# A change to a kernel

A Trainium2 kernel in raw Bass. Each change is traced through the code before it is run; then its result is given, and at the end why.

## The inputs

From the reference program:

~~~python
D_MODEL = 1024
BATCH = 1
SEQ = 512
DEPTH = 1
MEM_LEN = 256
FOX_HEADS = 8
FOX_HEAD_DIM = 64
DSA_HEADS = 8
DSA_HEAD_DIM = 64
IDX_HEADS = 8
IDX_DIM = 64
MEM_HEADS = 4
MEM_HEAD_DIM = 128
BRANCH_WIDTH = 512
N_BRANCHES = 3
D_FF = 2816
ROPE_THETA = 10000.0
Q_BLOCK = 128
TOPK_MAX = 256
EPS = 1e-6
SPLIT_SIZES = (
    BRANCH_WIDTH, BRANCH_WIDTH, BRANCH_WIDTH,
    FOX_HEADS,
    BRANCH_WIDTH, DSA_HEAD_DIM, DSA_HEAD_DIM,
    IDX_HEADS * IDX_DIM, IDX_DIM, IDX_HEADS,
    BRANCH_WIDTH,
    N_BRANCHES * D_MODEL,
)
SPLIT_POINTS = tuple(int(v) for v in np.cumsum(SPLIT_SIZES)[:-1])
D_IN = int(sum(SPLIT_SIZES))
HEAD_DIM = 64
N_HEADS_A = 8
N_KV_A = 2
N_HEADS_B = 8
N_KV_B = 2
WIDTH_A = N_HEADS_A * HEAD_DIM
WIDTH_B = N_HEADS_B * HEAD_DIM
MIX_WIDTH = WIDTH_A + WIDTH_B
WINDOW = 128
GRID_W = 64
D_FF_2 = ((8 * D_MODEL + 3 * 256 - 1) // (3 * 256)) * 256
IN_COLS = (N_HEADS_A + 2 * N_KV_A + N_HEADS_B + 2 * N_KV_B) * HEAD_DIM
def setup_inputs(seed=0):
    out = dict(first_inputs(seed))
    for name, value in second_inputs(seed + 1).items():
        if name != "x":
            out[name + "_2"] = value
    return out
def setup_inputs(seed=0):
    import zlib
    import numpy as np
    out = dict(_drawn_inputs(seed))
    spreads = {}
    factors = {'ffn1_norm': 3.6,
     'mix_norm': 3.261,
     'mem_norm': 8.0,
     'fox_q_norm': 8.0,
     'fox_k_norm': 8.0,
     'dsa_q_norm': 8.0,
     'dsa_k_norm': 8.0,
     'mem_q_norm': 8.0,
     'mem_k_norm': 8.0,
     'ffn2_norm': 5.041,
     'sink_b_2': 64.0,
     'norm_mix_pre_2': 7.77,
     'q_norm_a_2': 8.0,
     'k_norm_a_2': 8.0,
     'group_norm_a_2': 8.0,
     'group_norm_b_2': 8.0,
     'norm_mix_post_2': 8.0,
     'norm_ffn_pre_2': 8.0,
     'norm_ffn_post_2': 8.0}
    for name, (base, spread) in spreads.items():
        noise = np.random.default_rng([zlib.crc32(name.encode()), seed]).standard_normal(out[name].shape)
        drawn = base * np.exp(spread * noise) if base else spread * noise
        out[name] = __import__('jax').numpy.asarray(drawn.astype(out[name].dtype))
    for name, factor in factors.items():
        out[name] = (out[name] * factor).astype(out[name].dtype)
    return out
~~~

## The kernel

This version passes the check below. Parts that the changes do not touch are left out, as marked.

~~~python
from contextlib import ExitStack
import concourse.bass as bass
from concourse import mybir
ALU = mybir.AluOpType
ACT = mybir.ActivationFunctionType
AX = mybir.AxisListType
F32 = mybir.dt.float32
F32R = mybir.dt.float32r
I32 = mybir.dt.int32
P = 128
D = 1024
S = 512
# ... lines 13 to 15 left out
KC = D // P
# ... lines 17 to 33 left out
(G_F1, G_MIX, G_MEM, G_F2, G_PRE2, G_GN, G_POST2, G_FPRE2, G_FPOST2) = range(0, 72, 8)
G_FQ, G_FK, G_DQ, G_DK, G_MQ, G_MK, G_QA, G_KA, G_BF = range(72, 81)
N_GAIN = 82
C_ID, C_ONE, C_BLK, C_ROT, C_CAUSAL, C_UP, C_LOW, C_FREQ, C_SIGN = (
# ... lines 38 to 56 left out
def two_blocks(nc, t, out):
    ctx = ExitStack()
    with ctx:
# ... lines 60 to 67 left out
                n *= s
            return n
        def place(name, shape, dt=F32):
            a = top[0]
            top[0] += (size(shape) + 31) // 32 * 32
            return at(name, shape, a, dt)
        raw = place("raw", [P, RAW, D])
        w_hi = place("w_hi", [P, SPL, D], F32R)
        w_lo = place("w_lo", [P, SPL, D], F32R)
        hT = place("hT", [P, KC, S])
        const = place("const", [P, N_CONST + 2])
        ident_r = place("ident_r", [P, P], F32R)
        masks_r = place("masks_r", [P, 3, P], F32R)
        gain = place("gain", [P, N_GAIN + 2])
        cos1 = place("cos1", [P, S])
        sin1 = place("sin1", [P, S])
        iw_tok = place("iw_tok", [P, TT, HEADS])
        ones_r = place("ones_r", [P, P], F32R)
        zero_r = place("zero_r", [P, P], F32R)
        rowmax = place("rowmax", [P, 2, TT])
# ... lines 88 to 93 stand in the diff
        W = [work[:, i, :] for i in range(10)]
        shift = at("shift", [P, 2, S], work_at + 5 * 2048, F32R)
        den, sink_e, inverse, prob = W[3], W[2], W[4], W[7:10]
        ident = const[:, C_ID:C_ID + P]
        ones = const[:, C_ONE:C_ONE + P]
        blk64 = const[:, C_BLK:C_BLK + P]
        rot = const[:, C_ROT:C_ROT + P]
        base = top[0]
        u_at = base
        u_hi = at("u_hi", [P, KC, S], u_at, F32R)
        u_lo = at("u_lo", [P, KC, S], u_at + 16384, F32R)
        o_at = u_at + 32768
        x_at = o_at + 24576
        s_at = x_at + 24576
        assert s_at + 49152 <= nc.sbuf_usable_end, (s_at + 49152, nc.sbuf_usable_end)
        a_at = o_at
        x_tok = at("x_tok", [P, TT, D], a_at)
        gain_rows = at("gain_rows", [N_GAIN, P], a_at + 16384)
        pos_i = at("pos_i", [P, S], a_at + FT * 4096, I32)
        hid_hi = at("hid_hi", [P, FT, S], a_at, F32R)
# ... lines 114 to 189 left out
        mo = at("mo", [P, KC, S], a_at + 16384)
        out_tok = at("out_tok", [P, 2, D], a_at)
        c_dram = nc.dram_tensor("forget_sums", (2, HEADS, S), F32, kind="Internal").ap()
# ... lines 193 to 206 left out
        n_sq, n_acc, n_std, n_rec, n_t, n_hi, n_lo = (
# ... lines 208 to 233 left out
        def _(sp):
# ... lines 235 to 246 left out
            def panel(u, slot, w, a):
                unit(u, slot, raw_as(slot, KC), cols(w, a))
# ... lines 249 to 254 left out
            def ffn(u0, gate, up, down):
                def four(i):
                    for k in range(4):
                        panel(u0 + 4 * i + k, (u0 + k) % RAW, (gate, up)[k % 2], (2 * i + k // 2) * P)
# ... lines 259 to 281 left out
            with sp.Fori(0, 4) as i:
                for k, (w, a) in enumerate(((w_in, MQ), (kv, 0), (kv, BW), (w_in, IQ))):
                    panel(U_MEM + 4 * i + k, (U_MEM + k) % RAW, w, a + i * P)
            with sp.Fori(0, 4) as i:
                for k, a in enumerate((FQ, FK, FV, DQ)):
                    panel(U_FOX + 4 * i + k, (U_FOX + k) % RAW, w_in, a + i * P)
            with sp.Fori(0, 6) as i:
                for k in range(4):
                    panel(U_GATE + 4 * i + k, (U_GATE + k) % RAW, w_in, GT + (4 * i + k) * P)
            for mp in range(4):
                for place, n in enumerate(BRANCH_ORDER):
                    k = 3 * mp + place
                    slot = (U_BR + k) % RAW
                    unit(U_BR + k, slot, raw_as(slot, 4), cols(t["w_branch"][0, n], mp * 2 * P, 2 * P))
            def w_out(u0, w):
                with sp.Fori(0, 2) as i:
                    for k in range(4):
                        panel(u0 + 4 * i + k, (u0 + k) % RAW, w, (4 * i + k) * P)
# ... lines 300 to 302 left out
            for p in range(12):
                slot = (U_B2 + p) % RAW
                j, ab = p // 2 - 1, p % 2
                if j < 0 or j == 4:
                    panel(U_B2 + p, slot, w2, (KA, KB, VA, VB)[p % 2 + 2 * (j == 4)])
# ... lines 308 to 312 left out
                sp.wait_ge(split_ready, U_WO2 + m - RAW + 1)
                for ab in range(2):
                    for e in range(2):
                        rows = t["w_out_2"][0][512 * ab + 256 * e:512 * ab + 256 * (e + 1), m * P:(m + 1) * P]
                        sp.dma_start(raw_as(slot, KC)[HALVES[e], 4 * ab:4 * ab + 4, :],
                                     rows.rearrange("(j r) n -> r j n", r=HD)).then_inc(raw_loaded[slot], 16)
            ffn(U_GU3, t["w_gate_2"][0], t["w_up_2"][0], t["w_down_2"][0])
            for i in range(TT):
                sp.wait_ge(o_ready_a, i + 1)
                sp.wait_ge(o_ready_b, i + 1)
                sp.dma_start(out[0, i * P:(i + 1) * P, :], out_tok[:, i % 2, :]).then_inc(stored[i % 2], 16)
            for s in stored:
                sp.wait_ge(s, 16 * TT // 2)
        N_F1, N_MIX, N_MEM, N_F2, N_PRE, N_GRP, N_POST, N_FPRE, N_FPOST = range(9)
        SCALED = {N_MIX: 0, N_MEM: 1, N_GRP: 2, N_POST: 3, N_FPOST: 4}
        SPLITS = {N_F1: 0, N_MIX: 1, N_MEM: 2, N_F2: 3, N_PRE: 4, N_GRP: 5, N_FPRE: 6}
        H_PREP, H_MEM, H_FOX, H_DQ, H_B2 = 0, 1, 9, 17, 21
        R_PREP, R_IQ, R_DQ, R_B2 = 0, 2, 6, 10
        RR_PREP, RR_MEM, RR_FOX, RR_B2 = 0, 2, 6, 10
        S_MEM, S_FOX, S_IDX, S_DSA, S_B2 = 0, 12, 24, 29, 35
# ... lines 333 to 338 stand in the diff
            return 0, qt + 1
        def window(qt):
            return max(0, qt - 1), min(TT, qt + 2)
        def whole(qt):
            return 0, TT
        def memory(qt):
            return 0, MT
        def q_blocks(keys, kb):
            q = [i for i in range(TT) if keys(i)[0] <= kb < keys(i)[1]]
            return q[0], q[-1] + 1
        def pair(st, keys, q=None, extra=None, extra_t=None, sinks=None):
            return [{"st": st, "keys": keys, "q": q or (st[f"q{e}h"], st[f"q{e}l"]), "k": (st[f"k{e}h"], st[f"k{e}l"]),
                     "rows": HALVES[e], "den": HALVES[1 - e], "v": slice(e * HD, e * HD + P), "e": e,
                     "extra": extra, "extra_t": extra_t,
                     "sink": sinks + 4 * e if sinks is not None else None} for e in range(2)]
        def group(heads):
            return 1 if heads[0]["den"] is None else 2
        def steps_of(heads):
            steps = []
            n = 0
# ... lines 359 to 413 left out
        SUM_BANK = 4
# ... lines 415 to 482 left out
        def _(pe):
# ... lines 484 to 495 left out
            def panel(u, slot, b, rhs, before=None):
                unit_mm(u, bank[b], rhs[0], rhs[1], per=(slot,), before=before)
            def amid(c0, *steps):
                def before(c):
                    if c == c0:
                        for step in steps:
                            step()
                return before
            U = (u_hi, u_lo)
            def sum_chunk(ni, c, b, n=S, per=KC):
                pe.wait_ge(n_sq, ni * KC + c + 1)
                pe.matmul(bank[b][:, 0:n], ones, W[c % 2][:, 0:n], start=(c % per == 0),
                          stop=(c % per == per - 1)).then_inc(n_acc, 1)
            def sum_total(ni, b):
                pe.wait_ge(n_acc, ni * KC + KC - 1)
                pe.matmul(bank[b][:], ones, W[3], start=True, stop=True).then_inc(n_acc, 1)
            def norm_sum(ni, n=S, groups=1):
                per = KC // groups
                for c in range(KC):
                    sum_chunk(ni, c, c // per, n, per)
            def norm_wait(ni):
                def before(c):
                    pe.wait_ge(n_lo, SPLITS[ni] * KC + c + 1)
                return before
            def ffn(fi, u0, ni):
                def two(it, first):
                    for k in range(2):
                        f = 2 * it + k
                        u = u0 + 4 * it + 2 * k
                        if not first:
# ... lines 526 to 532 stand in the diff
                        panel(u + 1, 1, 2 * k + 1, U)
                two(0, True)
                with pe.Fori(1, FT // 2) as it:
                    two(it, False)
                d0 = u0 + 2 * FT
                def down(j, slot, start, stop):
                    pe.wait_ge(split_ready, d0 + j + 1)
                    pe.wait_ge(f_lo, fi * FT + j + 1)
                    for m in (4, 5, 6, 7, 0, 1, 2, 3):
                        if start and m == 0:
                            pe.wait_ge(f_up, fi * FT + FT)
                        wh = w_hi[:, slot, m * P:(m + 1) * P]
                        wl = w_lo[:, slot, m * P:(m + 1) * P]
                        pe.matmul(bank[m][:], wh, hid_hi[:, j, :], start=start, stop=False)
                        pe.matmul(bank[m][:], wh, hid_lo[:, j, :], start=False, stop=False)
                        last = pe.matmul(bank[m][:], wl, hid_hi[:, j, :], start=False, stop=stop)
                    last.then_inc(unit_done, 1)
                down(0, 0, True, False)
                down(1, 1, False, False)
                with pe.Fori(1, FT // 2 - 1) as it:
# ... lines 553 to 582 left out
            def attend(done, heads, part="all", hooks={}):
                s0, t0, b0, h0 = done[:4]
                steps = steps_of(heads)
                def scores(h, qt):
# ... lines 587 to 595 left out
                    sums = [(job["q"][0][:, q], job["k"][0][:, k], 0, (hi - lo) * P)]
                    if job["extra"]:
                        sums += job["extra"](job["e"], qt, lo, hi)
                    for i, (lhs, rhs, c0, c1) in enumerate(sums):
                        last = pe.matmul(o[:, c0:c1], lhs, rhs, start=i == 0, stop=i == len(sums) - 1)
# ... lines 601 to 677 left out
            ffn(0, U_GU1, N_F1)
            norm_sum(N_MIX)
            for k in range(4):
                pe.wait_ge(n_std, N_MIX + 1)
                panel(U_PREP + k, k % SPL, k, U, norm_wait(N_MIX) if k == 0 else None)
# ... lines 683 to 701 left out
            def mem_head(i, second, first):
                u, h = U_MEM + 4 * i, H_MEM + 2 * i
                panel(u, 0, 2, U)
                def sum_q():
                    if second:
                        pe.wait_ge(h_std, h - 1)
                    head_sum(h, 6, W[0], ones)
                def km_hook(c):
                    if first:
                        norm_wait(N_MEM)(c)
# ... lines 712 to 714 left out
                def sum_k():
                    if second:
                        pe.wait_ge(h_std, h)
                    head_sum(h + 1, 7, W[2], ones, MEM)
                unit_mm(u + 2, bank[4], m_hi, m_lo, n=MEM, per=(0,), before=amid(6, sum_k))
# ... lines 720 to 725 left out
                panel(u + 3, 1, 5, U, amid(3, v))
# ... lines 727 to 737 left out
            def fox_pair(i, second):
# ... lines 739 to 742 left out
                panel(u, 0, 2, U)
# ... lines 744 to 747 left out
                panel(u + 1, 1, 3, U, amid(3, sum_q))
# ... lines 749 to 752 left out
                panel(u + 2, 0, 4, U, amid(3, sum_k))
# ... lines 754 to 759 left out
                panel(u + 3, 1, 5, U, amid(3, v))
# ... lines 761 to 768 left out
            def gates(i, first, hooks=(None,) * 4):
                for k in range(4):
                    if not first:
                        pe.wait_ge(g_sig, 4 * i + k - 3)
                    panel(U_GATE + 4 * i + k, k % SPL, 2 + k, U, hooks[k])
# ... lines 774 to 794 left out
            with pe.Fori(2, 6) as i:
                gates(i, False, (None, amid(3, lambda: head_sum(H_DQ + i - 2, 6, W[4], blk64)), None, None))
# ... lines 797 to 828 left out
            def w_out(u0, rhs, r0, before=None, later=None):
                for i in range(2):
                    for k in range(4):
# ... lines 832 to 834 left out
                        panel(u0 + m, k % SPL, k, rhs, before if m == 0 else later(m) if later else None)
# ... lines 836 to 838 left out
            ffn(1, U_GU2, N_F2)
            def mixer_in():
                u = U_B2
                def sum_a(j):
                    if j:
                        pe.wait_ge(h_std, H_B2 + j)
                    head_sum(H_B2 + j, 6, W[7 + 2 * (j % 2)], blk64)
                def turn_b(j):
                    pe.wait_ge(r_raw, RR_B2 + j + 1)
                    if j:
                        pe.wait_ge(r_out, R_B2 + 2 * j - 1)
                    rotate(0, raw_b[:, j % 2, :])
                def turn_a(j):
                    pe.wait_ge(h_out, H_B2 + j + 1)
                    if j:
                        pe.wait_ge(r_out, R_B2 + 2 * j)
                    rotate(7, raw_a[:, j % 3, :])
                def first_key(c):
                    if c == 0:
                        pe.wait_ge(f_out, KC + 3)
                    norm_wait(N_PRE)(c)
                panel(u, 0, 2, U, first_key)
                panel(u + 1, 1, 3, U)
# ... lines 862 to 868 stand in the diff
                    j = p // 2 - 1
                    at_c = {}
                    if p == 4:
                        at_c = {2: lambda: turn_a(0), 4: lambda: sum_a(1), 5: lambda: turn_b(1)}
                    elif p % 2 == 0:
                        at_c = {2: lambda: turn_b(j), 4: lambda: sum_a(j)}
                    else:
                        at_c = {6: lambda: turn_a(j)}
                    if p == 11:
                        at_c[5] = lambda: (pe.wait_ge(r_out, R_B2 + 9), attend(A_B2, b2_heads, part="first"))
                        at_c[7] = lambda: (pe.wait_ge(h_std, H_B2 + 5), values(VR_B2, 6, W[0]))
                    return lambda c: at_c[c]() if c in at_c else None
                for p in range(4, 12):
                    j = (p - 4) // 2
                    if p % 2 == 0:
                        pe.wait_ge(qa_raw, j + 1)
                    else:
                        pe.wait_ge(r_raw, RR_B2 + j + 1)
                    panel(u + p, p % SPL, 2 + p % 4, U, hooks(p))
                attend(A_B2, b2_heads, part="rest", hooks={
# ... lines 889 to 891 left out
            norm_sum(N_GRP, groups=2)
            pe.wait_ge(n_std, N_GRP + 2)
            w_out(U_WO2, U, 8, norm_wait(N_GRP), lambda m: amid(4, lambda: sum_chunk(N_POST, m - 1, SUM_BANK)))
            sum_chunk(N_POST, KC - 1, SUM_BANK)
            pe.wait_ge(n_std, N_POST + 2)
            ffn(2, U_GU3, N_FPRE)
            norm_sum(N_FPOST)
            pe.wait_ge(n_std, N_FPOST + 2)
            pe.wait_ge(x_ready, 3 * KC)
            for i in range(TT):
                if i >= 2:
                    pe.wait_ge(o_ready_a, i - 1)
                    pe.wait_ge(o_ready_b, i - 1)
                for half in range(2):
                    for c in range(4):
                        last = pe.transpose(bank[2 * (i % 2) + half][:, c * P:(c + 1) * P],
                                            hT[:, 4 * half + c, i * P:(i + 1) * P], ident)
                    last.then_inc(ot_done, 1)
        @block.scalar
# ... lines 911 to 922 stand in the diff
                    act.activation(W[2 + g][:, 0:n], bank[b + g][:, 0:n], ACT.Sqrt, scale=groups / D, bias=EPS).then_inc(n_std, 1)
            def norm_hi(ni, dst, n=S):
# ... lines 925 to 938 stand in the diff
                    act.wait_ge(f_gate, fi * FT + f + 1)
                    if not first:
                        act.wait_ge(f_prod, fi * FT + f - 1)
                    act.activation(W[6 + k], W[k], ACT.Silu).then_inc(f_silu, 1)
                def high(f, k):
                    act.wait_ge(f_prod, fi * FT + f + 1)
                    act.activation(hid_hi[:, f, :], W[8 + k], ACT.Copy).then_inc(f_hi, 1)
                def two(it, first):
                    for k in range(2):
                        f = 2 * it + k
                        silu(f, k, first)
                        high(f, k)
                two(0, True)
                with act.Fori(1, FT // 2) as it:
                    two(it, False)
            def head_square(i, u, b, sq, rw, n=S):
                act.wait_ge(unit_done, u + 1)
                act.activation(sq[:, 0:n], bank[b][:, 0:n], ACT.Square).then_inc(h_sq, 1)
                copy(rw[:, 0:n], bank[b][:, 0:n], h_raw)
            def head_std(i, b, sq, width, n=S):
                act.wait_ge(h_sum, i + 1)
                act.activation(sq[:, 0:n], bank[b][:, 0:n], ACT.Sqrt, scale=1.0 / width, bias=EPS).then_inc(h_std, 1)
# ... lines 961 to 966 left out
            def attend(done, heads, put, hooks={}):
                s0, t0, b0, h0, g0 = done
# ... lines 969 to 987 left out
                def output(h):
# ... lines 989 to 992 left out
                    if h % size == 0 and not (isinstance(g0, int) and g0 + h == 0):
                        act.wait_ge(a_rec, g0 + h // size)
# ... lines 995 to 1016 left out
            act.dma_start(x_tok[:], t["x"][0].rearrange("(i p) d -> p i d", p=P)).then_inc(ld_x, 16)
            act.dma_start(const[:, 0:N_CONST], t["const"]).then_inc(ld_const, 16)
            act.wait_ge(gain_zero, 1)
            for row, name in ((G_F1, "ffn1_norm"), (G_MIX, "mix_norm"), (G_MEM, "mem_norm"), (G_F2, "ffn2_norm"),
                              (G_PRE2, "norm_mix_pre_2"), (G_POST2, "norm_mix_post_2"),
                              (G_FPRE2, "norm_ffn_pre_2"), (G_FPOST2, "norm_ffn_post_2")):
                act.dma_start(gain_rows[row:row + KC, :], t[name][0].rearrange("(c p) -> c p", p=P)).then_inc(ld_gain, 16)
            for k, name in enumerate(("group_norm_a_2", "group_norm_b_2")):
                for e in range(2):
                    act.dma_start(gain_rows[G_GN + 4 * k:G_GN + 4 * k + 4, HALVES[e]],
                                  t[name][0, 256 * e:256 * (e + 1)].rearrange("(c p) -> c p", p=HD)).then_inc(ld_gain, 16)
            for row, name in ((G_FQ, "fox_q_norm"), (G_FK, "fox_k_norm"), (G_DQ, "dsa_q_norm"), (G_DK, "dsa_k_norm"),
                              (G_QA, "q_norm_a_2"), (G_KA, "k_norm_a_2")):
                for h in range(2):
                    act.dma_start(gain_rows[row:row + 1, h * HD:(h + 1) * HD], t[name]).then_inc(ld_gain, 16)
            act.dma_start(gain_rows[G_MQ:G_MQ + 1, :], t["mem_q_norm"]).then_inc(ld_gain, 16)
            act.dma_start(gain_rows[G_MK:G_MK + 1, :], t["mem_k_norm"]).then_inc(ld_gain, 16)
            act.dma_start(gain_rows[G_BF:G_BF + 1, 0:HEADS], t["b_forget"]).then_inc(ld_gain, 16)
            act.dma_start(pos_i[:], t["positions"].to_broadcast([P, S])).then_inc(ld_pos, 16)
            act.dma_start(sink[:], t["sink_b_2"].to_broadcast([P, HEADS])).then_inc(ld_sink, 16)
# ... lines 1037 to 1043 stand in the diff
            act.activation(cos1[:], W[1], ACT.Sin).then_inc(trig_a, 1)
            def f_here(fi):
                return lambda c: act.wait_ge(f_out, fi * KC + c + 1)
            squares(N_MIX, hT, f_here(0))
            act.dma_start(m_tok[:], t["mem"][0].rearrange("(i p) d -> p i d", p=P)).then_inc(ld_mem, 16)
            norm_std(N_MIX)
            norm_hi(N_MIX, u_hi)
            act.wait_ge(n_lo, (N_MIX + 1) * KC)
            act.wait_ge(unit_done, U_PREP + 1)
            copy(W[7][0:HD], bank[0][0:HD, :], r_raw)
            raw_copy(U_PREP + 1, 1, W[2])
            head_square(H_PREP, U_PREP + 2, 2, W[0], W[1])
            value_copy(U_PREP + 3, 3, dvT[:])
            head_std(H_PREP, 4, W[0], HD)
            act.wait_ge(iw_t, 1)
            act.activation(iw_tok[:], bank[5][:, 0:TT * HD].rearrange("p (i n) -> p i n", i=TT)[:, :, 32:32 + HEADS],
                           ACT.Copy, scale=float(HEADS ** -0.5 * HD ** -0.5)).then_inc(iw_ready, 1)
            act.wait_ge(fg, 3)
            act.activation(W[9][0:HEADS], W[9][0:HEADS], ACT.Exp).then_inc(fg_a, 1)
            act.wait_ge(fg_a, 1)
# ... lines 1064 to 1118 left out
            with act.Fori(0, 2) as i:
                for k, st in enumerate((fst, fst2)):
                    for e in range(2):
                        r = HALVES[1 - e].start
                        sums = c_dram[:, bass.ds(4 * i + 2 * k + e, 1), :].rearrange("a b n -> a (b n)")
                        act.dma_start(st[f"q{e}h"][r:r + 2, :].bitcast(F32), sums).then_inc(ld_c, 16)
                        act.dma_start(st[f"k{e}h"][r + 2:r + 4, :].bitcast(F32), sums).then_inc(ld_c, 16)
# ... lines 1126 to 1145 left out
            with act.Fori(2, 6) as i:
                act.wait_ge(h_out, H_DQ + i - 2)
                act.activation(W[4], dq[:, bass.ds(i - 2, 1), :].rearrange("p a n -> p (a n)"), ACT.Square).then_inc(h_sq, 1)
# ... lines 1149 to 1168 left out
            gained_hi(N_F2, G_F2, lambda c: act.wait_ge(res, c + 1))
            ffn(1)
            gained_hi(N_PRE, G_PRE2, f_here(1), b=5)
            act.dma_start(tab2[:], t["rope2"]).then_inc(ld_tab, 16)
            def mixer_in():
                def square_a(j):
# ... lines 1175 to 1177 left out
                    act.activation(W[7 + 2 * (j % 2)], raw_a[:, j % 3, :], ACT.Square).then_inc(h_sq, 1)
# ... lines 1179 to 1216 left out
            squares(N_POST, mo, lambda c: act.wait_ge(res, KC + c + 1))
            norm_std(N_POST, b=SUM_BANK)
            gained_hi(N_FPRE, G_FPRE2, lambda c: act.wait_ge(x_ready, KC + c + 1))
# ... lines 1220 to 1228 left out
        def _(dve):
            def norm_recip(std_no, n=S, groups=1):
                for g in range(groups):
                    dve.wait_ge(n_std, std_no + g + 1)
                    dve.reciprocal(W[2 + g][:, 0:n], W[2 + g][:, 0:n]).then_inc(n_rec, 1)
            def norm_split(ni, std_no, src, g0, hi, lo, n=S, groups=1):
                norm_recip(std_no, n, groups)
                per = KC // groups
                def low(c):
                    dve.wait_ge(n_hi, SPLITS[ni] * KC + c + 1)
                    dve.tensor_tensor(lo[:, c, :], W[4 + c % 2][:, 0:n], hi[:, c, :].bitcast(F32),
                                      ALU.subtract).then_inc(n_lo, 1)
                dve.wait_ge(n_rec, std_no + groups)
                for c in range(KC):
                    if c >= 2:
                        dve.wait_ge(n_lo, SPLITS[ni] * KC + c - 1)
                    dve.scalar_tensor_tensor(out=W[4 + c % 2][:, 0:n], in0=src[:, c, :], scalar=gain[:, g0 + c:g0 + c + 1],
                                             in1=W[2 + c // per][:, 0:n], op0=ALU.mult, op1=ALU.mult).then_inc(n_t, 1)
                    if c:
                        low(c - 1)
                low(KC - 1)
            def gained_low(ni, g0, c):
# ... lines 1251 to 1264 stand in the diff
                    for k in range(2):
                        f = 2 * it + k
                        u = u0 + 4 * it + 2 * k
                        if not first:
                            dve.wait_ge(f_lo, fi * FT + f - 1)
                        dve.wait_ge(unit_done, u + 1)
                        dve.tensor_tensor(W[k], bank[2 * k][:], W[2], ALU.mult).then_inc(f_gate, 1)
                        dve.wait_ge(unit_done, u + 2)
                        dve.tensor_tensor(W[4 + k], bank[2 * k + 1][:], W[2], ALU.mult).then_inc(f_up, 1)
                        dve.wait_ge(f_up, fi * FT + f + 1)
                        dve.wait_ge(f_silu, fi * FT + f + 1)
                        dve.tensor_tensor(W[8 + k], W[6 + k], W[4 + k], ALU.mult).then_inc(f_prod, 1)
                        dve.wait_ge(f_hi, fi * FT + f + 1)
                        dve.tensor_tensor(hid_lo[:, f, :], W[8 + k], hid_hi[:, f, :].bitcast(F32),
                                          ALU.subtract).then_inc(f_lo, 1)
                two(0, True)
                with dve.Fori(1, FT // 2) as it:
                    two(it, False)
                if between:
# ... lines 1284 to 1290 left out
            def half_residual(m):
                dve.scalar_tensor_tensor(out=hT[:, m, :], in0=bank[m][:], scalar=0.5, in1=hT[:, m, :],
                                         op0=ALU.mult, op1=ALU.add).then_inc(f_out, 1)
# ... lines 1294 to 1299 left out
            def rope(j, src, b, cos, sin, tmp, dst_):
# ... lines 1301 to 1309 left out
                dve.tensor_tensor(dst_, dst_, tmp, ALU.add).then_inc(r_out, 1)
# ... lines 1311 to 1313 left out
            def attend(done, heads, put, part="all", hooks={}, lows=True):
                s0, t0, b0, h0, g0 = done
# ... lines 1316 to 1345 left out
                def output(g):
                    last = (g + 1) * group(heads) - 1
                    dve.wait_ge(a_o, h0 + last + 1)
                    if last in sunk:
                        k = sunk.index(last) // 2 + 1
                        dve.wait_ge(a_e, t0 + max(x[3] for x in steps if x[0] == last) + 1)
                        dve.tensor_tensor(den, den, sink_e, ALU.add).then_inc(a_den, 1)
                        dve.wait_ge(a_den, k)
                    if g:
                        dve.wait_ge(a_out, g0 + g)
                    dve.reciprocal(inverse, den).then_inc(a_rec, 1)
                    dve.wait_ge(a_rec, g0 + g + 1)
# ... lines 1358 to 1403 left out
            def norm_add(ni, std_no, src, g0, x0, also=None):
                norm_recip(std_no)
                dve.wait_ge(n_rec, std_no + 1)
                def add(c):
                    dve.wait_ge(n_t, SCALED[ni] * KC + c + 1)
                    dve.tensor_tensor(hT[:, c, :], hT[:, c, :], W[4 + c % 2], ALU.add).then_inc(x_ready, 1)
                for c in range(KC):
                    if c >= 2:
                        dve.wait_ge(x_ready, x0 + c - 1)
                    dve.scalar_tensor_tensor(out=W[4 + c % 2], in0=src[:, c, :], scalar=gain[:, g0 + c:g0 + c + 1],
                                             in1=W[2], op0=ALU.mult, op1=ALU.mult).then_inc(n_t, 1)
                    if c:
                        add(c - 1)
                    if c >= 2 and also:
                        also(c - 2)
                add(KC - 1)
                if also:
                    also(KC - 2)
                    also(KC - 1)
            dve.memset(gain_rows[:], 0.0).then_inc(gain_zero, 1)
            for c in range(KC):
                dve.wait_ge(xt_done, c + 1)
                dve.tensor_copy(hT[:, c, :], bank[c][:]).then_inc(x_ready, 1)
            dve.wait_ge(gain_t, 1)
            dve.tensor_copy(gain[:, 0:N_GAIN], bank[1][:, 0:N_GAIN]).then_inc(const_r, 1)
            dve.wait_ge(const_r, 1)
            for g, scale in ((G_FQ, HD ** -0.5), (G_DQ, HD ** -0.5), (G_QA, HD ** -0.5), (G_MQ, P ** -0.5)):
                last = dve.tensor_scalar(gain[:, g:g + 1], bank[1][:, g:g + 1], float(scale), None, ALU.mult)
            last.then_inc(gain_ready, 1)
# ... lines 1433 to 1438 stand in the diff
            dve.memset(zero_r[:].bitcast(F32), 0.0)
            dve.tensor_copy(masks_r[:], const[:, C_CAUSAL:C_CAUSAL + 3 * P].rearrange("p (m n) -> p m n", m=3))
            def angles():
                step = [0]
                def link(ins):
                    step[0] += 1
                    ins.then_inc(trig, 1)
                    dve.wait_ge(trig, step[0])
                ROUND = 12582912.0
                PI = 3.1415925
                TWO_PI = (6.28125, 0.0019350051879882812, 3.0199159819567e-07)
                a, n, m = W[3], W[4], W[5]
                dve.wait_ge(ld_pos, 16)
                link(dve.tensor_copy(a, pos_i[:]))
                link(dve.tensor_scalar(a, a, const[:, C_FREQ:C_FREQ + 1], None, ALU.mult))
                link(dve.tensor_scalar(n, a, 1.0 / 6.283185307179586, ROUND, ALU.mult, ALU.add))
                link(dve.tensor_scalar(n, n, ROUND, None, ALU.subtract))
                link(dve.tensor_scalar(m, a, 1.0 / 6.283185307179586, 0.25, ALU.mult, ALU.add))
                link(dve.tensor_scalar(m, m, ROUND, None, ALU.add))
                link(dve.tensor_scalar(m, m, ROUND, None, ALU.subtract))
                for dst_, turns, quarter in ((W[0], n, 0.0), (W[1], m, 1.5707963267948966)):
                    src = a
                    for part in TWO_PI:
                        link(dve.scalar_tensor_tensor(out=dst_, in0=turns, scalar=-part, in1=src,
                                                      op0=ALU.mult, op1=ALU.add))
                        src = dst_
                    link(dve.tensor_scalar(dst_, dst_, quarter, PI, ALU.add, ALU.min))
# ... lines 1466 to 1469 left out
            ffn(0, U_GU1, N_F1, N_F1, half_residual, angles)
            norm_split(N_MIX, N_MIX, hT, G_MIX, u_hi, u_lo)
# ... lines 1472 to 1474 left out
            dve.tensor_scalar(z, W[7][0:HEADS], gain[0:HEADS, G_BF:G_BF + 1], None, ALU.add).then_inc(fg, 1)
# ... lines 1476 to 1484 left out
            dve.tensor_tensor_scan(e, W[6][0:HEADS], z, 0.0, ALU.mult, ALU.add).then_inc(fg, 1)
# ... lines 1486 to 1529 left out
            def index_pair(i, first):
                for k in range(6):
# ... lines 1532 to 1537 left out
                    else:
                        dve.wait_ge(ix_acc, 6 * i + k - 2)
                        dve.scalar_tensor_tensor(out=sc, in0=W[k % 3][:, 0:n], scalar=weight, in1=sc,
                                                 op0=ALU.mult, op1=ALU.add).then_inc(ix_acc, 1)
# ... lines 1542 to 1545 left out
            for qt in range(1, TT):
                d = score[:, qt, qt * P:(qt + 1) * P]
                dve.tensor_tensor(d, d, const[:, C_CAUSAL:C_CAUSAL + P], ALU.add).then_inc(tk_rep, 1)
# ... lines 1549 to 1580 left out
            for place, n in enumerate(BRANCH_ORDER):
                c = slice(4 * n, 4 * n + 4)
                dve.wait_ge(o_split_hi, place + 1)
                dve.tensor_tensor(o_lo[:, c, :], oT[:, c, :], o_hi[:, c, :].bitcast(F32), ALU.subtract).then_inc(o_split, 1)
            def mixed(mp, first):
                if not first:
                    dve.wait_ge(b_lo, 2 * mp)
                for place, n in enumerate(BRANCH_ORDER):
                    dve.wait_ge(unit_done, U_BR + 3 * mp + place + 1)
                    for half in range(2):
                        dve.tensor_tensor(W[3 * half + n], bank[2 * n + half][:], sig[:, KC * n + 2 * mp + half, :],
                                          ALU.mult).then_inc(b_mul, 1)
                for half in range(2):
                    dve.wait_ge(b_mul, 6 * mp + 5 + half)
                    dve.tensor_tensor(W[3 * half], W[3 * half], W[3 * half + 1], ALU.add).then_inc(b_add, 1)
                for half in range(2):
                    dve.wait_ge(b_add, 4 * mp + 1 + half)
                    dve.tensor_tensor(W[3 * half], W[3 * half], W[3 * half + 2], ALU.add).then_inc(b_add, 1)
                for half in range(2):
                    dve.wait_ge(b_hi, 2 * mp + half + 1)
                    dve.tensor_tensor(mix_lo[:, 2 * mp + half, :], W[3 * half], mix_hi[:, 2 * mp + half, :].bitcast(F32),
                                      ALU.subtract).then_inc(b_lo, 1)
            mixed(0, True)
            with dve.Fori(1, 4) as mp:
                mixed(mp, False)
# ... lines 1606 to 1628 stand in the diff
                    dve.wait_ge(unit_done, U_B2 + 2 * j + 1)
                    if j >= 3:
                        dve.wait_ge(s_lo, S_B2 + 2 * (j - 3) + 2)
                    dve.tensor_tensor(raw_a[:, j % 3, :], bank[2 + 2 * (j % 2)][:], r_all, ALU.mult).then_inc(qa_raw, 1)
                def raw_v_of(e):
                    dve.wait_ge(unit_done, U_B2 + 10 + e + 1)
                    dve.tensor_tensor(W[e], bank[4 + e][:], r_all, ALU.mult).then_inc(v_raw, 1)
                def norm_a(j):
                    head_norm(H_B2 + j, W[7 + 2 * (j % 2)], raw_a[:, j % 3, :], G_KA if j == 0 else G_QA)
                def turn_a(j):
                    x = raw_a[:, j % 3, :]
                    rope(R_B2 + 2 * j + 1, x, 7, tab2[:, 0, :], tab2[:, 1, :], turn_tmp[:], x)
                def turn_b(j):
                    x = raw_b[:, j % 2, :]
                    rope(R_B2 + 2 * j, x, 0, tab2[:, 2, :], tab2[:, 3, :], turn_tmp[:], x)
                def low_a(j):
                    s = S_B2 + (LAST_A if j == 4 else 2 * j + 1)
                    if j == 0:
                        halves_low(s, (ast["k0l"], ast["k1l"]), raw_a[:, 0, :], (ast["k0h"], ast["k1h"]))
                    else:
# ... lines 1649 to 1667 left out
                turn_b(0)
# ... lines 1669 to 1671 left out
                for j in range(1, 5):
                    norm_a(j)
                    if j < 4:
                        raw_a_of(j + 1)
                    else:
                        raw_v_of(0)
                    turn_b(j)
                    low_a(j - 1)
                    dve.wait_ge(h_out, H_B2 + j + 1)
                    if j < 4:
                        turn_a(j)
                        low_b(j)
                def put(r, g):
                    return o2T[r, (g % 2) * 4 + g // 2, :]
                attend(A_B2, b2_heads, put, part="first")
                attend(A_B2, b2_heads, put, part="rest", lows=False, hooks={
                    0: lambda: value_low(S_B2 + V_A, ast, 6), 1: lambda: raw_v_of(1), 2: lambda: turn_a(4),
                    3: lambda: (low_b(4), low_a(4)), 5: lambda: value_low(S_B2 + V_B, bst, 5)})
            mixer_in()
            norm_split(N_GRP, N_GRP, o2T, G_GN, u_hi, u_lo, groups=2)
# ... lines 1692 to 1698 stand in the diff
            norm_add(N_FPOST, N_FPOST + 1, fT, G_FPOST2, 2 * KC)
            for i in range(TT):
                dve.wait_ge(ot_done, 2 * i + 1)
                if i >= 2:
                    dve.wait_ge(stored[i % 2], 16 * (i // 2))
                dve.tensor_copy(out_tok[:, i % 2, 0:512], bank[2 * (i % 2)][:]).then_inc(o_ready_a, 1)
def constants():
    import numpy as np
    c = np.zeros((P, N_CONST), np.float32)
    i = np.arange(P)
    c[:, C_ID:C_ID + P] = np.eye(P)
    c[:, C_ONE:C_ONE + P] = 1.0
    c[:, C_BLK:C_BLK + P] = i[:, None] // HD == i[None, :] // HD
    c[i, C_ROT + (i ^ 32)] = 1.0
    c[:, C_CAUSAL:C_CAUSAL + P] = np.where(i[None, :] > i[:, None], NEG, 0.0)
    c[:, C_UP:C_UP + P] = np.where(i[None, :] > i[:, None], NEG, 0.0)
    c[:, C_LOW:C_LOW + P] = np.where(i[None, :] < i[:, None], NEG, 0.0)
    pairs = np.arange(0, HD, 2, dtype=np.float32) / np.float32(HD)
    freq = np.power(np.float32(10000.0), -pairs).astype(np.float32)
# ... lines 1718 to 1751 left out
~~~

## The check

Each version is built for the chip and then run in the instruction-level simulator with its race detector on. The run must end, and the outputs must be finite and agree with the reference within bounds. A version can fail by a data race, a semaphore race, a deadlock, NaN or inf, wrong values, a read of memory that it has not written, or a refusal by the build. The simulator fills memory that was never written with NaN and refuses most reads of bytes that still belong to an earlier tile.

## Change 1, to the kernel above

~~~diff
--- before.py
+++ after.py
@@ -88,6 +88,7 @@
         negmax = place("negmax", [P, 2, TT])
         sink = place("sink", [P, HEADS])
         best8 = place("best8", [P, TT, 8])
+        root_one = place("root_one", [P, 8])
         top[0] = (top[0] + 63) // 64 * 64
         work_at = top[0]
         work = place("work", [P, 10, S])
@@ -333,6 +334,8 @@
         VR_PREP, VR_MEM, VR_FOX, VR_B2 = 0, 1, 5, 9
         VT_MEM, VT_FOX, VT_DSA, VT_B2 = 0, 4, 8, 9
         A_MEM, A_FOX, A_DSA, A_B2 = (0, 0, 0, 0, 0), (16, 8, 8, 4, 4), (48, 40, 40, 12, 8), (80, 72, 72, 20, 12)
+        def square_of(ni, c):
+            return W[(0, 1, 4, 5, 6, 7, 8, 9)[c] if ni == N_PRE else c % 2]
         def done_before(base, per, i):
             return tuple(a + b * i for a, b in zip(base, per))
         def causal(qt):
@@ -526,7 +529,7 @@
                             pe.wait_ge(f_gate, fi * FT + f - 1)
                         hook = None
                         if first:
-                            hook = amid(2, lambda: sum_total(ni, SUM_BANK)) if k else norm_wait(ni)
+                            hook = amid(7 if ni == N_F1 else 1, lambda: sum_total(ni, SUM_BANK)) if k else norm_wait(ni)
                         panel(u, 0, 2 * k, U, hook)
                         if not first:
                             pe.wait_ge(f_up, fi * FT + f - 1)
@@ -862,7 +865,7 @@
                 def sums():
                     pe.wait_ge(f_out, KC + 6)
                     sum_total(N_PRE, 5)
-                panel(u + 2, 0, 4, U, amid(2, sums, lambda: turn_b(0)))
+                panel(u + 2, 0, 4, U, lambda c: sums() if c == 0 else turn_b(0) if c == 3 else None)
                 pe.wait_ge(n_std, N_PRE + 1)
                 panel(u + 3, 1, 5, U, amid(1, lambda: sum_a(0)))
                 def hooks(p):
@@ -911,12 +914,15 @@
         def _(act):
             def copy(out_, in_, s, **kw):
                 act.activation(out_, in_, ACT.Copy, **kw).then_inc(s, 1)
+            def load_root():
+                act.activation(root_one[:, 0:1], ones[:, 0:1], ACT.Sqrt)
             def squares(ni, src, ready, n=S):
                 for c in range(KC):
                     ready(c)
                     if ni * KC + c >= 2:
                         act.wait_ge(n_acc, ni * KC + c - 1)
                     act.activation(W[c % 2][:, 0:n], src[:, c, :], ACT.Square).then_inc(n_sq, 1)
+                load_root()
             def norm_std(ni, n=S, groups=1, b=0):
                 act.wait_ge(n_acc, ni * KC + KC)
                 for g in range(groups):
@@ -925,14 +931,20 @@
                 for c in range(KC):
                     act.wait_ge(n_t, SCALED[ni] * KC + c + 1)
                     act.activation(dst[:, c, :], W[4 + c % 2][:, 0:n], ACT.Copy).then_inc(n_hi, 1)
-            def gained_hi(ni, g0, ready, b=SUM_BANK):
+            def gained_hi(ni, g0, ready, b=SUM_BANK, eager=True):
+                def square(c):
+                    if c >= 2 and ni != N_PRE:
+                        act.wait_ge(n_acc, ni * KC + max(1, c - 2))
+                    act.activation(square_of(ni, c), hT[:, c, :], ACT.Square).then_inc(n_sq, 1)
                 for c in range(KC):
                     ready(c)
                     act.activation(u_hi[:, c, :], hT[:, c, :], ACT.Identity, scale=gain[:, g0 + c:g0 + c + 1]).then_inc(n_hi, 1)
-                for c in range(KC):
-                    if c >= 2:
-                        act.wait_ge(n_acc, ni * KC + max(1, c - 2))
-                    act.activation(W[c % 2], hT[:, c, :], ACT.Square).then_inc(n_sq, 1)
+                    if eager:
+                        square(c)
+                if not eager:
+                    for c in range(KC):
+                        square(c)
+                load_root()
                 norm_std(ni, b=b)
             def ffn(fi):
                 def silu(f, k, first):
@@ -1037,7 +1049,7 @@
             def x_here(c):
                 act.wait_ge(x_ready, c + 1)
             act.wait_ge(gain_ready, 1)
-            gained_hi(N_F1, G_F1, x_here)
+            gained_hi(N_F1, G_F1, x_here, eager=False)
             ffn(0)
             act.wait_ge(trig, N_ANGLE)
             act.activation(sin1[:], W[0], ACT.Sin).then_inc(trig_a, 1)
@@ -1251,14 +1263,14 @@
                 dve.wait_ge(n_hi, SPLITS[ni] * KC + c + 1)
                 dve.scalar_tensor_tensor(out=u_lo[:, c, :], in0=hT[:, c, :], scalar=gain[:, g0 + c:g0 + c + 1],
                                          in1=u_hi[:, c, :].bitcast(F32), op0=ALU.mult, op1=ALU.subtract).then_inc(n_lo, 1)
-            def add_squares(ni):
-                for c in range(1, KC):
-                    dve.wait_ge(n_sq, ni * KC + c + 1)
-                    if c > 1:
-                        dve.wait_ge(n_acc, ni * KC + c - 1)
-                    dve.tensor_tensor(W[3], W[0] if c == 1 else W[3], W[c % 2], ALU.add).then_inc(n_acc, 1)
+            def add_square(ni, c):
+                if c == 0:
+                    return
+                dve.wait_ge(n_sq, ni * KC + c + 1)
+                if c > 1:
+                    dve.wait_ge(n_acc, ni * KC + c - 1)
+                dve.tensor_tensor(W[3], square_of(ni, 0) if c == 1 else W[3], square_of(ni, c), ALU.add).then_inc(n_acc, 1)
             def ffn(fi, u0, ni, std_no, finish, between=None):
-                add_squares(ni)
                 norm_recip(std_no)
                 dve.wait_ge(n_rec, std_no + 1)
                 def two(it, first):
@@ -1433,6 +1445,8 @@
             dve.wait_ge(gain_ready, 1)
             for c in range(KC):
                 gained_low(N_F1, G_F1, c)
+            for c in range(KC):
+                add_square(N_F1, c)
             dve.wait_ge(ld_const, 16)
             dve.tensor_copy(ident_r[:], ident)
             dve.tensor_copy(ones_r[:], ones)
@@ -1606,23 +1620,27 @@
             for m in range(KC):
                 dve.wait_ge(unit_done, U_WO + m + 1)
                 dve.tensor_tensor(hT[:, m, :], bank[m % 4][:], hT[:, m, :], ALU.add).then_inc(res, 1)
+                if m:
+                    add_square(N_F2, m - 1)
                 if 1 <= m <= 4:
                     gained_low(N_F2, G_F2, m - 1)
             for c in range(4, KC):
                 gained_low(N_F2, G_F2, c)
+            add_square(N_F2, KC - 1)
             def residual_and_low(m):
                 half_residual(m)
                 if m:
                     gained_low(N_PRE, G_PRE2, m - 1)
             ffn(1, U_GU2, N_F2, N_F2, residual_and_low)
             gained_low(N_PRE, G_PRE2, KC - 1)
+            for c in range(KC):
+                add_square(N_PRE, c)
             value_ones(ast)
             value_ones(bst)
             empty_halves(ast, ("kh", "kl"))
             empty_halves(bst, ("kh", "kl"))
             def mixer_in():
                 r_all = W[2]
-                add_squares(N_PRE)
                 norm_recip(N_PRE)
                 dve.wait_ge(n_rec, N_PRE + 1)
                 def raw_a_of(j):
@@ -1692,7 +1710,7 @@
             for m in range(KC):
                 dve.wait_ge(unit_done, U_WO2 + m + 1)
                 dve.tensor_copy(mo[:, m, :], bank[m % 4][:]).then_inc(res, 1)
-            norm_add(N_POST, N_POST + 1, mo, G_POST2, KC, lambda c: gained_low(N_FPRE, G_FPRE2, c))
+            norm_add(N_POST, N_POST + 1, mo, G_POST2, KC, lambda c: (gained_low(N_FPRE, G_FPRE2, c), add_square(N_FPRE, c)))
             def to_fT(m):
                 dve.tensor_copy(fT[:, m, :], bank[m][:]).then_inc(f_out, 1)
             ffn(2, U_GU3, N_FPRE, N_FPRE + 1, to_fT)
~~~

### Trace

1. Hunks in order.
 - `root_one`, [P, 8] F32, is placed before the 64-byte alignment of `top`.
 - `square_of(ni, c)` names `W[0,1,4..9]` for N_PRE and `W[c % 2]` otherwise.
 - PE `ffn`: `sum_total` into bank 4 moves from chunk 2 to chunk 7 for N_F1 and to chunk 1 for the others.
 - PE `mixer_in`: `sums` (bank 5) moves to chunk 0 and `turn_b(0)` to chunk 3.
 - ACT: `load_root` (Sqrt of `ones[:, 0:1]`) is added after the squares.
 - ACT `gained_hi`: squares are interleaved with the hi copies unless `eager=False`, which only N_F1 uses. N_PRE loses its `n_acc` waits.
 - DVE: `add_squares` becomes `add_square`, called before `ffn` or `mixer_in` at four places (N_F1, N_F2, N_PRE, N_FPRE). It touches W[3], `n_sq` and `n_acc`.

2. Space. `root_one` takes 32 bytes and the alignment can turn that into 0 or 64. RAW, SPL and N_CONST are in left-out lines, so the total cannot be formed exactly. With RAW=4, SPL=2 and about 900 constant columns, the sum before alignment is 60640 bytes, which aligned to 60672; with the new 32 bytes it is 60672 already. On that estimate the base does not move: 60672 + 20480 + 131072 = 212224, against about 212992 usable by the Trainium skill's SBUF page. Nothing printed shows an overflow.

3. `load_root` operands: SBUF F32 in and out, one column, legal for ScalarE. Are the ones loaded before the first read? ACT first reaches it in `gained_hi(N_F1...)`, behind `act.wait_ge(gain_ready, 1)`. That comes from DVE after `gain_t`, which is a PE transpose. The PE transposes use `ident`, a part of the same `const` DMA, so the PE must have seen `ld_const`; its wait is in left-out lines. The read follows the load through that chain. `C_ONE` is set to 1.0, so the result is finite and unread.

4. Are repeated writes of `root_one` an unordered overwrite? `load_root` has no increment. Each call is followed by the Sqrt of `norm_std`, which increments `n_std`; ScalarE's queue is strict FIFO by the Trainium skill. FIFO alone is not taken as completion: DVE waits `n_std`, forms the reciprocal, and ACT later waits on products of it (`f_gate` in an ffn, `n_t` in `norm_hi`). An engine-attached increment on the later ACT instruction comes after the earlier ones in the one pipeline; the code itself publishes `zero_r` and `masks_r` with no increment of their own. The calls are far apart behind such chains, so this does not look like a race.

5. N_F1 counts. ACT does all hi copies, then squares: square 2 waits `n_acc >= 1`, square 7 waits 5. DVE runs `gained_low` 0..7 (needing only `n_hi`), then adds. Add 1 waits `n_sq >= 2` and raises `n_acc` to 1; add 2 waits `n_sq >= 3` and `n_acc >= 1`; add 7 ends at 7. PE waits 7 at chunk 7 of the third panel and makes 8. No add depends on the PE. `norm_std` then sees 8, and DVE's `norm_recip` follows. The chain closes.

6. Does a square overwrite one still needed? Square c goes to `W[c % 2]`, last read by add c-2, whose count is c-2; for c=2 the reader is add 1. `max(1, c - 2)` is exactly that. Both W[0] at c=2 and W[1] at c=3 need only add 1.

7. N_F2 (base 24), eager. DVE m=0: `res`=1. m=1: `res`=2, add_square(0) returns, low(0) waits hi 0, which needs `res >= 1`. m=2: add 1 waits `n_sq >= 26`; ACT has done hi0, sq0, hi1, sq1 with `res` 2. m=3: add 2 needs sq2, which needs `n_acc >= 25`, met by add 1. m=7: add 6 needs sq6, which needs 28, met by add 4. Then low 4..7, and hi 7 needs only `res` 8 and sq6; add 7 needs sq7, which waits 29. `n_acc` reaches 31 and `sum_total` gives 32. No cycle.

8. Squares now start after the first residual. Are W[0], W[1] and W[3] still live from `mixed`? Their last reads are ACT's mix_hi copy and DVE's `mix_lo` subtraction, which increments `b_lo`. The output product contracts every mix chunk, so its first `unit_done` follows all of `b_lo`, and `res` follows that. The exact PE wait is left out, but the first output unit needs every chunk in the passing order as well. W[3] is also read by mix_hi, and DVE waits `b_hi` before its subtraction. Closed.

9. N_PRE: W[4..9] without waits. `ffn(1)` uses W[4+k], W[6+k], W[8+k]. Its last read is the `hid_lo` subtraction, incrementing `f_lo`; `down` waits `f_lo` for every j; `half_residual` follows the finished down product; ACT waits `f_out >= KC + c + 1` before hi c. Thus square 0 and all later ones come after those reads. W[0] and W[1] were read by Silu, on ACT itself, before that chain. W[2], W[3] are skipped by the tuple, so `r_all` and the sum are not hit.

10. What overwrites W[4..9] before the adds read them? On DVE the eight `add_square(N_PRE, c)` calls precede `value_ones` and `mixer_in`. ACT's next writes, such as `W[7 + 2 * (j % 2)]`, come after `norm_std`, which waits `n_acc` 40, beyond all the adds. `shift` overlays W[5], W[6]; the printed lines do not show its users. The destination of `tab2` is left out, but its DMA is issued after `norm_std`, as before.

11. N_PRE progress. DVE's low(7) follows `half_residual(7)`; adds 1..7 wait only for `n_sq` and each other. PE panels u and u+1 wait `n_lo`, then `sums` at chunk 0 of u+2 waits `f_out >= KC + 6` (bank 5 drained) and `n_acc >= 39`. Bank 4 takes the panel, bank 5 the sum, so the zero regions do not meet. `turn_b(0)` at chunk 3 waits `r_raw`; even if that value needs the norm, `sums` is already issued, and neither ACT nor DVE needs u+2 for it. u+3 writes bank 5 only after `n_std`.

12. N_FPRE (base 56). `also(0)` runs at c=2 after add(1); `also(1)` at c=3 adds W[0]+W[1] once sq1 is done. `also(2)` at c=4 needs hi2, hence `x_ready` KC+3, issued by add(2) at c=3, and sq2 needs 57 from `also(1)`. `also(7)` needs sq7, which waits 61, met by add 5. W[2] and W[4], W[5] of `norm_add` are not used for squares. W[0], W[1] were read by the N_POST `sum_chunk`, done at `n_acc` 56, which ACT waited for. The new adds start after that same value, so `n_acc` cannot mix its producers. W[2] is rewritten only after `n_acc` 64.

13. Bank 4 with the earlier `sum_total`: the open panel is bank 2. For N_FPRE, PE waits `n_std >= N_POST + 2` first, so the old sum has been read. For N_F1, `n_lo` implies the transposes in bank 4 were copied. Chunk 1 instead of 2 adds no wait that PE itself must satisfy.

14. No fault is found. The riskiest access is the unguarded N_PRE squares in W[4..9]; `act.wait_ge(f_out, fi * KC + c + 1)` closes it before, and the `n_acc` wait in `norm_std` closes it after. The remaining doubt is the unprinted layout and users of the work area. The forecast is a pass.

Verdict before the run: it passes the check (chance of passing: 85 in 100).

### Result

The version passed the check. It also gave the right result on a Trainium2 chip.

## Why change 1 passed

A near version deadlocked:

~~~text
DeadlockException: Deadlock detected!
simulate(): machine quiescent with 63 timeline(s) still parked — deadlock:
  core 0 I-10454: parked on SemWait { wait: SyncWait { sync_type: semaphore, id: 133, ant_name: Some("n_hi"), wait_mode: sem_ge_imm, wait_value: Some(36), wait_reg: None }, receive_overhead_ns: 7 }
  core 0 I-1105: parked on SemWait { wait: SyncWait { sync_type: semaphore, id: 109, ant_name: Some("unit_done"), wait_mode: sem_ge_imm, wait_value: Some(213), wait_reg: None }, receive_overhead_ns: 35 }
[cut]
~~~

From that version to this one:

~~~diff
--- before.py
+++ after.py
@@ -335,4 +335,6 @@
         VT_MEM, VT_FOX, VT_DSA, VT_B2 = 0, 4, 8, 9
         A_MEM, A_FOX, A_DSA, A_B2 = (0, 0, 0, 0, 0), (16, 8, 8, 4, 4), (48, 40, 40, 12, 8), (80, 72, 72, 20, 12)
+        def square_of(ni, c):
+            return W[(0, 1, 4, 5, 6, 7, 8, 9)[c] if ni == N_PRE else c % 2]
         def done_before(base, per, i):
             return tuple(a + b * i for a, b in zip(base, per))
@@ -932,7 +934,7 @@
             def gained_hi(ni, g0, ready, b=SUM_BANK, eager=True):
                 def square(c):
-                    if c >= 2:
+                    if c >= 2 and ni != N_PRE:
                         act.wait_ge(n_acc, ni * KC + max(1, c - 2))
-                    act.activation(W[c % 2], hT[:, c, :], ACT.Square).then_inc(n_sq, 1)
+                    act.activation(square_of(ni, c), hT[:, c, :], ACT.Square).then_inc(n_sq, 1)
                 for c in range(KC):
                     ready(c)
@@ -1268,5 +1270,5 @@
                 if c > 1:
                     dve.wait_ge(n_acc, ni * KC + c - 1)
-                dve.tensor_tensor(W[3], W[0] if c == 1 else W[3], W[c % 2], ALU.add).then_inc(n_acc, 1)
+                dve.tensor_tensor(W[3], square_of(ni, 0) if c == 1 else W[3], square_of(ni, c), ALU.add).then_inc(n_acc, 1)
             def ffn(fi, u0, ni, std_no, finish, between=None):
                 norm_recip(std_no)
~~~

The place most able to break is `gained_hi` for N_PRE, where each square but the last now sits between two hi copies on ACT. DVE runs `gained_low(N_PRE, G_PRE2, m - 1)` inside `ffn(1, ...)`, and all N_PRE `add_square` calls only afterwards.

The near version had `if c >= 2:` there. Square 2 then waits for `n_acc` 4*8+1 = 33, which only add 1 supplies. ACT has by then issued hi 0, 1 and 2, so `n_hi` stops at 32+3 = 35. DVE's low(3) waits for 32+3+1 = 36, the value in the message, and add 1 lies behind it on the same queue. Each engine waits for the other. The printed `unit_done` 213 is one more parked wait; its place in the cycle is not shown.

`if c >= 2 and ni != N_PRE:` removes ACT's side of the cycle. Dropping that wait is safe only because `square_of` gives the eight N_PRE squares eight separate buffers, and `add_square` reads the same ones. N_F2 and N_FPRE keep the wait because their adds are interleaved with the lows. N_F1 keeps it with `eager=False`, so all hi copies precede the squares. The deciding rule, program order per engine plus semaphore counts, comes from the code; the message confirms it.

The trace in hindsight. The forecast was right. Steps 9 and 11 decided it: squares "without waits" into free buffers, and adds that "wait only for `n_sq` and each other". No conclusion is false, but step 8 gives W[1] the wrong last read: in `mixed` that is the first `b_add`, which comes before the `mix_lo` subtraction, so the ordering still holds. However, the trace never says why the wait had to go: step 14 calls the overwrite of W[4..9] the riskiest access, while the sharper risk was the cycle between square 2, low(3) and add 1. Step 2 rests on guessed RAW, SPL and constant counts; steps 3, 8 and 10 lean partly on left-out lines, and step 4 on a guess about completion. The pass settles the doubts of steps 2 and 4 for the build and the race detector. Step 13 leaves N_F2's bank 4 undiscussed.

To carry over. When per-chunk work is interleaved on one engine, check every wait in it against where the other engine issues the matching increment; if that increment lies behind a wait on the first engine's next chunk, move the increment ahead of that wait, as the adds of N_F2 and N_FPRE do, or give up the interleaving, as N_F1 does with `eager=False`, or drop the first engine's wait and give each chunk its own buffer.
